# A change to a kernel

A Trainium2 kernel in Tile. Each change is traced through the code before it is run; then its result is given, and at the end why.

## The inputs

From the reference program:

~~~python
D_MODEL = 1024
BATCH = 1
SEQ = 256
DEPTH = 2
PLE_DIM = 256
N_EVEN = (DEPTH + 1) // 2
N_ODD = DEPTH // 2
DA_HEADS = 4
DA_HEAD_DIM = 64
DA_V_DIM = 2 * DA_HEAD_DIM
DA_QK_WIDTH = DA_HEADS * 2 * DA_HEAD_DIM
DA_WIDTH = DA_HEADS * DA_V_DIM
ROPE_THETA = 500000.0
ROT_DIM = DA_HEAD_DIM // 4
Q_BLOCK = 128
SC_WIDTH = 512
SC_WIDTH_CONV = 3
EVEN_IN_WIDTH = 3 * DA_QK_WIDTH // 2 * 2 // 2 * 0 + DA_QK_WIDTH * 2 + DA_WIDTH + 3 * SC_WIDTH
GM_WIDTH = D_MODEL
GM_GROUPS = 8
GM_GROUP_CH = GM_WIDTH // GM_GROUPS
GM_CHUNK = 128
D_FF = 2816
N_EXPERTS = 8
TOP_K = 2
MOE_BLOCK = 256
RMS_EPS = 1e-6
LN_EPS = 1e-5
HEAD_DIM = 64
D_MIX = D_MODEL
N_MIXERS = 4
N_GROUP_HEADS = D_MIX // (N_MIXERS * HEAD_DIM)
QB = 128
NEG = -1e30
TINY = 1e-30
BIG = 1e9
SWA_HEADS = N_GROUP_HEADS
SWA_KV_HEADS = 2
SWA_WINDOW = 128
MLA_HEADS = N_GROUP_HEADS
MLA_Q_RANK = 3 * D_MODEL // 16
MLA_KV_RANK = D_MODEL // 8
MLA_NOPE = 64
MLA_ROPE = 32
MLA_V = 64
ROPE_THETA_2 = 10000.0
NSA_CMP_LEN = 32
def setup_inputs(seed=0):
    out = dict(first_inputs(seed))
    for name, value in second_inputs(seed + 1).items():
        if name != "x":
            out[name + "_2"] = value
    return out
def setup_inputs(seed=0):
    import zlib
    import numpy as np
    out = dict(_drawn_inputs(seed))
    spreads = {}
    factors = {'ln_ple': 3.44,
     'c_ln_b': 4.944,
     'norm_mix_g_2': 8.0,
     'norm_mlp_g_2': 4.542,
     'b_ada_2': 2.674,
     'swa_sinks_2': 28.112,
     'mla_q_norm_g_2': 8.0,
     'mla_kv_norm_g_2': 8.0,
     'nsa_cmp_pos_k_2': 8.0,
     'nsa_cmp_pos_v_2': 31.15,
     'nsa_cmp_k_w1_2': 4.334,
     'nsa_cmp_k_w2_2': 4.198,
     'final_norm_g_2': 8.293}
    for name, (base, spread) in spreads.items():
        noise = np.random.default_rng([zlib.crc32(name.encode()), seed]).standard_normal(out[name].shape)
        drawn = base * np.exp(spread * noise) if base else spread * noise
        out[name] = jnp.asarray(drawn.astype(out[name].dtype))
    for name, factor in factors.items():
        out[name] = (out[name] * factor).astype(out[name].dtype)
    return out
~~~

## The kernel

This version passes the check below. Parts that the changes do not touch are left out, as marked.

~~~python
import contextlib
import math
import concourse.bass as bass
import concourse.tile as tile
from concourse import mybir
F32 = mybir.dt.float32
F32R = mybir.dt.float32r
BF = mybir.dt.bfloat16
I32 = mybir.dt.int32
U32 = mybir.dt.uint32
AF = mybir.ActivationFunctionType
OP = mybir.AluOpType
AX = mybir.AxisListType
PSUM = bass.MemoryType.PSUM
T = 256
D = 1024
KD = 8
DFF = 2816
NE = 8
NL = 4
# ... lines 21 to 26 left out
def _flat(ap):
    n = len(ap.shape)
# ... lines 29 to 33 left out
def experts():
    ch = []
    for f in range(6):
        for nm, w in (("m1", "moe_w1"), ("m3", "moe_w3")):
            if f < 5:
                for h in range(2):
                    ch.append(((nm, f, h), [128, 4, 512], w, 512 * h, 512, 512 * f, 512))
            else:
                ch.append(((nm, f, 0), [128, 8, 256], w, 0, D, 512 * f, 256))
        for h in range(2 if f < 5 else 1):
# ... lines 44 to 50 stand in the diff
    if f < 2:
        return [(nm, e, 2 * f + n, h) for h in range(2) for n in range(2)]
    return [(nm, e, 4, 0), (nm, e, 5, 0), (nm, e, 4, 1)]
def down_keys(e, f):
    if e < NL:
        return [("m2", e, f, h) for h in range(2 if f < 5 else 1)]
    return [("m2", e, 2 * f + n, h) for n in range(2) for h in range(2 if 2 * f + n < 5 else 1)]
def stream():
    ch = []
    def pack(key, nm, i, parts):
        ch.append((key, [128, KD, sum(n for _, n in parts)], [(nm, i, 0, D, c, n) for c, n in parts]))
    def cols(key, nm, i, c0, n=256):
        pack(key, nm, i, [(c0, n)])
    def rows(key, nm, i, r0, n=256):
        ch.append((key, [128, n // 128, D], [(nm, i, r0, n, 0, D)]))
# ... lines 66 to 86 left out
    for n in range(len(steps) + 1):
        keys = up_keys("m1", *steps[n]) + up_keys("m3", *steps[n]) if n < len(steps) else []
        keys += down_keys(*steps[n - 1]) if n else []
# ... lines 90 to 93 left out
    for l in range(2):
        for n, parts in enumerate((
# ... lines 96 to 98 left out
            pack((f"c{n}", l), "w_in_2", (l,), parts)
# ... lines 100 to 107 left out
def lay_out(inputs):
    import numpy as np
    ch = [c for c in stream() if c[2]]
    out = np.empty(sum(128 * s[1] * s[2] for _, s, _ in ch), np.float32)
    o = 0
    for _, shape, blocks in ch:
        n = 128 * shape[1] * shape[2]
        to = out[o:o + n].reshape(2, 128, shape[1] // 2, shape[2])
        c = 0
        for nm, i, r0, nr, c0, nc in blocks:
            w = inputs[nm][i][r0:r0 + nr, c0:c0 + nc]
            to[..., c:c + nc] = w.reshape(2, shape[1] // 2, 128, nc).transpose(0, 2, 1, 3)
# ... lines 120 to 122 left out
def lay_out_experts(inputs):
# ... lines 124 to 126 left out
    for n, (_, shape, nm, r0, nr, c0, nc) in enumerate(ch):
        w = inputs[nm][0, :, r0:r0 + nr, c0:c0 + nc].reshape(NE, 2, shape[1] // 2, 128, nc)
        out[:, 2 * n:2 * n + 2] = w.transpose(0, 1, 3, 2, 4).reshape(NE, 2, 128, 1024)
    return out
class Halves:
    def __init__(self, t):
        self.t, self.h = t, t[0].shape[1]
        self.shape = [128, self.h * len(t), t[0].shape[2]]
# ... lines 135 to 137 left out
class Prog:
    def __init__(self, tc, a, st, look=2, raw=3, dbg=None):
        self.tc, self.nc, self.a, self.st = tc, tc.nc, a, st
        self.dbg = dbg or {}
        self.look, self.nraw = look, raw
# ... lines 143 to 145 left out
    def pool(self, name, bufs=1, **k):
        return self.st.enter_context(self.tc.tile_pool(name=name, bufs=bufs, **k))
    def big(self, name, shape, dt=F32):
        return self.p8.tile(shape, dt, tag="B8", name=name)
    def psum(self, tag, name, shape=(128, 512), dt=F32):
        if tag not in self.banks:
            tag = "ac"
        pool = self.pm if tag in ("mm", "st") else self.pp
        return pool.tile(list(shape), dt, tag=tag, name=name, bufs=self.banks[tag])
    def mm(self, name, shape=(128, 512), dt=F32):
        return self.psum("mm", name, shape, dt)
    def ac(self, name, shape=(128, 512), dt=F32):
        return self.psum("ac", name, shape, dt)
# ... lines 159 to 167 left out
    def add(self, gen, follows=False):
        self.bgq.append((gen, follows))
# ... lines 170 to 178 left out
    def bg(self, n=1):
        for _ in range(n):
# ... lines 181 to 185 left out
            if self.bgq and len(self.active) < self.cap:
                g = self.bgq.pop(0)[0]
                try:
                    next(g)
                    self.active.append(g)
# ... lines 191 to 195 left out
    def plan(self):
        self.ch = stream()
        off = 0
        self.at = []
        for _, shape, blocks in self.ch:
            self.at.append(off)
            if blocks:
                off += 128 * shape[1] * shape[2]
        self.at_key = {c[0]: n for n, c in enumerate(self.ch)}
        self.at_expert = {c[0]: n for n, c in enumerate(experts())}
        self.i_load = self.i_split = self.i_get = 0
# ... lines 207 to 216 stand in the diff
        return self.ch[i][2] is None and self.ch[i][0][1] >= NL
    def packed(self, i, h):
        key, shape, blocks = self.ch[i]
        if blocks is None:
            n, src = 2 * self.at_expert[key[:1] + key[2:]] + h, self.a["moe"]
# ... lines 222 to 224 left out
        n = shape[1] * shape[2] // 2
        src = self.a["stream"]
        return bass.AP(tensor=src.tensor, offset=src.offset + self.at[i] + 128 * n * h, ap=[[n, 128], [1, n]])
    def _load(self):
        i = self.i_load
        _, shape, _ = self.ch[i]
        n = shape[1] // 2
        if self.extra:
            r = [x.rearrange("p (k n) -> p k n", k=n) for x in self.extra.pop(0)]
        else:
            home = next((x for x in self.homes if x["free"] and x["ok"](i)), None)
            if home is None:
                return False
            home["free"] -= 1
# ... lines 239 to 245 stand in the diff
        self.i_load += 1
        return True
    def leave(self, i):
        if i in self.at_home:
            self.at_home.pop(i)["free"] += 1
    def half(self, raw):
        nc = self.nc
        hi = self.p_hi.tile(raw.shape, F32R, tag="hi", name="hi")
        lo = self.p_lo.tile(raw.shape, F32R, tag="lo", name="lo")
        with self.after(*self.hold):
            nc.scalar.activation(hi, raw, AF.Copy)
            nc.vector.tensor_sub(lo, raw, hi.bitcast(F32))
        return hi, lo
    def _split(self, first=()):
        i = self.i_split
        raws = self.raws.pop(i)
        if self.plain(i):
            self.parts[i] = Halves(raws)
        else:
            hl = list(first) + [self.half(r) for r in raws[len(first):]]
            self.parts[i] = tuple(Halves([x[n] for x in hl]) for n in range(2))
            self.leave(i)
        self.i_split += 1
    def fill(self):
# ... lines 270 to 279 stand in the diff
            self._split()
            self.fill()
    def get(self, key):
        i = self.i_get
        assert self.ch[i][0] == key, (self.ch[i][0], key)
        self.fill()
        while self.i_split <= i:
            self._split()
            self.fill()
        self.i_get += 1
        if self.plain(i):
            self.got.append(i)
        return self.parts.pop(i)
# ... lines 293 to 295 left out
    def hilo(self, hi, lo, src):
        self.nc.scalar.activation(hi, src, AF.Copy)
        self.nc.vector.tensor_sub(lo, src, hi.bitcast(F32))
    def rsqrt(self, out, ss, inv_n, eps):
        nc = self.nc
        t = self.p_s.tile(list(ss.shape), F32, tag="rq1", name="rqt", bufs=1)
        ms = self.p_s.tile(list(ss.shape), F32, tag="rq2", name="rqm", bufs=1)
# ... lines 303 to 305 left out
    def newton(self, out, t, ms):
        nc = self.nc
        y = self.p_s.tile(list(ms.shape), F32, tag="rq4", name="rqy", bufs=1)
# ... lines 309 to 312 left out
    def mmT(self, ps, w, x, j, nk=KD, start=True, m=128):
# ... lines 314 to 322 left out
    def mmX(self, ps, x, w, tb, c0=0, nc_=256):
# ... lines 324 to 328 left out
        for k in range(KD):
            for p, q in ((xhi, whi), (xhi, wlo), (xlo, whi)):
                nc.tensor.matmul(ps, p[:, k, t], q[:, k, c0:c0 + nc_], start=n == 0, stop=n == 3 * KD - 1,
                                 skip_group_check=True)
                n += 1
    def xt(self, name, n=T):
        return self.p_x.tile([128, KD, n], F32R, tag="X", name=name)
    def out_pair(self, i, h):
# ... lines 337 to 339 left out
        ps = self.ac("oTp", (128, 2, 2, 128))
# ... lines 341 to 344 left out
        self.final.append(ps)
# ... lines 346 to 349 left out
        for b in range(2):
            for n, ps in enumerate(self.final):
# ... lines 352 to 359 left out
    def begin_x(self, g=None, sh=None, g2=None):
# ... lines 361 to 364 left out
        hi, lo = self.xt("xhi", n), self.xt("xlo", n)
        if sh is not None:
            self.nc.gpsimd.memset(hi[:, :, T + 1:].bitcast(F32), 0.0)
            self.nc.gpsimd.memset(lo[:, :, T + 1:].bitcast(F32), 0.0)
            self.hilo(hi[:, :, T], lo[:, :, T], sh)
        if g2 is not None:
            gg = self.p_s.tile([128, KD], F32, tag="gg", name="gg", bufs=1)
            self.nc.vector.tensor_mul(gg, g, g2)
            g = gg
        self.nx = (hi, lo, g, g2)
# ... lines 375 to 380 left out
    def prep_x(self, i, h):
        nc = self.nc
        hi, lo, g, _ = self.nx
        for j in range(2):
            k = 2 * i + j
            last = (nc.scalar.activation(hi[:, k, 0:T], h[:, j], AF.Identity, scale=g[:, k:k + 1]),
# ... lines 387 to 418 left out
    def get_r(self):
        nc = self.nc
        ssq = self.psum("st", "ssq", (128, 2, 2))
        for n, sq in enumerate(self.sqs):
# ... lines 423 to 443 left out
    def spread(self, rc):
        nc = self.nc
        dg = self.p_s.tile([128, 2, 128], F32, tag="diag", name="diag")
        ps = self.psum("st", "rsp", (128, T))
# ... lines 448 to 452 left out
        if self.nx[0].shape[2] > T:
# ... lines 454 to 457 left out
    def finish(self, i, ps, gate=None):
# ... lines 459 to 467 left out
    def outproj(self, keys, x, nxt, gate=None):
        for i in range(4):
# ... lines 470 to 472 left out
            ps = self.mm("op", (128, 2, T))
# ... lines 474 to 479 left out
    def ffn(self, nf, up, dkey, nxt, gate=None):
        acc = [self.ac(f"y{i}", (128, 2, T)) for i in range(4)]
        G = {}
        def down(f):
# ... lines 484 to 489 left out
            for dt in range(KD):
# ... lines 491 to 509 left out
        ghi = self.p_ph.tile([128, 2, T], F32R, tag="ghi", name="ghi", bufs=2)
        glo = self.p_ph.tile([128, 2, T], F32R, tag="glo", name="glo", bufs=2)
        return ghi, glo
    def setup(self):
        nc, a = self.nc, self.a
        self.p_c = self.pool("const")
# ... lines 516 to 524 stand in the diff
    def setup2(self):
        nc, a, c = self.nc, self.a, self.p_c
        self.hT = c.tile([128, KD, T], F32, name="hT")
        for i in range(4):
            nc.sync.dma_start(self.hT[:, 2 * i:2 * i + 2], a["xT"][:, 2 * i:2 * i + 2])
        self.sv = c.tile([128, 224], F32, name="sv_sb")
        nc.scalar.dma_start(self.sv, a["vec"])
        self.svo = dict(VEC)
# ... lines 533 to 549 left out
        for i in range(4):
            last = self.prep_x(i, self.hT[:, 2 * i:2 * i + 2])
            if i == 2:
                with self.after(*last):
                    h = self.half(self.raws[0][0])
# ... lines 555 to 559 left out
        self.first = last
# ... lines 561 to 598 left out
    def rope_tables(self, pos, freqs, nm):
# ... lines 600 to 602 left out
        for i, f in enumerate(freqs):
# ... lines 604 to 628 left out
    def rope(self, t1, t2, cos, sin, shape, pool, nm):
        nc = self.nc
        u = [pool.tile(list(shape), F32, tag=f"{nm}{i}", name=f"{nm}{i}") for i in range(4)]
# ... lines 632 to 637 left out
    def ple_proj(self, l):
        nc, a = self.nc, self.a
        pt, hi, lo = self.pt
# ... lines 641 to 649 left out
    def ple(self, l, nxt):
# ... lines 651 to 657 left out
        for i in range(4):
# ... lines 659 to 666 left out
            sg = self.p_ph.tile([128, 2, T], F32, tag="sg", name="sg", bufs=2)
# ... lines 668 to 698 left out
        ps = self.psum("st", "adaps", (128, 6, 8))
# ... lines 700 to 704 left out
        for _ in range(n):
# ... lines 706 to 808 left out
        ps = self.ac("onT", (128, 2, T))
# ... lines 810 to 835 left out
    def softmax(self, s, ps, op, dist, scale, nm, sm, sink=None):
# ... lines 837 to 848 left out
        ps = self.psum("pT", "pTp", (128, 384))
# ... lines 850 to 852 left out
    def da_head(self, h, qp, kT, v, oA):
        nc, p = self.nc, self.p_ph
        S = []
# ... lines 856 to 875 left out
        ps = self.ptrans(E[0], "w")
# ... lines 877 to 902 left out
    def gm_mixer(self):
# ... lines 904 to 906 left out
        v = self.big("gv", [128, 2, 1024])
        u = self.big("gu", [128, KD, T])
        xhi, xlo = self.xt("ghi8"), self.xt("glo8")
        sums = p.tile([128, 2, 4], F32, name="lns")
        for i in range(4):
            w = self.get(("cin", 4 + i))
            ps = self.mm("cv", (128, 2, 256))
# ... lines 914 to 922 left out
        def ln():
            mu = p.tile([128, 2], F32, name="lnmu")
            nc.vector.tensor_reduce(mu, sums, axis=AX.X, op=OP.add)
# ... lines 926 to 940 left out
        for i in range(4):
            w = self.get(("cin", i))
            ps = self.mm("cu", (128, 2, T))
# ... lines 944 to 949 left out
        for i in range(4):
            ps = self.ac("vs", (128, 2, 2, 128))
# ... lines 952 to 963 left out
    def moe(self, nxt):
        nc, a = self.nc, self.a
        p = self.p_ph
        rw = p.tile([128, 512], F32, tag="mg", name="rw", bufs=2)[:, :KD * NE].rearrange("p (k e) -> p k e", e=NE)
        nc.scalar.dma_start(rw, a["router_w"][0].rearrange("(k p) e -> p k e", p=128))
        rwh = p.tile([128, KD, NE], F32R, name="rwh")
        rwl = p.tile([128, KD, NE], F32R, name="rwl")
# ... lines 971 to 981 left out
        xtk = [self.xt(f"xtk{q}").rearrange("p (s b k) t -> p s b (k t)", s=2, b=2) for q in range(2)]
        def rows(s, b, q, f):
            ps = self.ac("xtp", (128, 512), F32R)
            for j in range(4):
                nc.tensor.transpose(ps[:, 128 * j:128 * j + 128], x[s][:, 4 * q + j, 128 * b:128 * b + 128],
                                    self.identr)
            return f(xtk[q][:, s, b], ps.bitcast(F32))
        def act(out, ps):
            return nc.scalar.activation(out, ps, AF.Copy)
        for s in range(2):
# ... lines 992 to 1000 stand in the diff
        self.mmT(lg, (rwh, rwl), x, 0, m=NE)
        lgs = p.tile([128, 512], F32, tag="mg", name="lgs", bufs=2)[:NE, :T]
        nc.vector.tensor_copy(lgs, lg)
        lp = self.mm("lg", (128, 2, NE))
        for b in range(2):
# ... lines 1006 to 1023 left out
        rk = self.mm("rk", (128, 3, NE))
# ... lines 1025 to 1040 left out
        nc.vector.tensor_reduce(place, w8, axis=AX.X, op=OP.add)
# ... lines 1042 to 1044 left out
        def placed(out, x):
            nc.vector.tensor_mul(w8, Pm, x[:, None, :].to_broadcast(sq))
            return nc.vector.tensor_reduce(out, w8, axis=AX.X, op=OP.add)
# ... lines 1048 to 1051 left out
        first = None
        over = p.tile([128, NE], F32, name="over")
        placed(over, cnt)
        nc.vector.tensor_scalar(over[:, NL:], over[:, NL:], 64.0, None, op0=OP.add)
        ovm = p.tile([128, 1], F32, name="ovm")
        nc.vector.tensor_reduce(ovm, over, axis=AX.X, op=OP.max)
# ... lines 1058 to 1067 left out
        def gates():
# ... lines 1069 to 1082 left out
            ghl = p.tile([128, 2, NE, 4], F32R, name="ghl", tag="ghl", bufs=1)
            self.hilo(ghl[:, :, :, 0], ghl[:, :, :, 1], gp)
            self.hilo(ghl[:, :, :, 2], ghl[:, :, :, 3], self.rc[:, :, None].to_broadcast([128, 2, NE]))
            return ghl
        io64 = p.tile([128, 2, 64], F32, name="io64")
        nc.gpsimd.iota(io64, pattern=[[0, 2], [1, 64]], base=0, channel_multiplier=0,
                       allow_small_or_imprecise_dtypes=True)
        io64 = io64.rearrange("p a b -> p (a b)")
        def slots(es, off=0, io=io8):
            S = p.tile([128, 2, len(es), 128], F32R, tag="ST" if off else "S", name="S", bufs=2 if off else 1)
            for n, e in enumerate(es):
                for b in range(2):
                    if off:
                        nc.vector.tensor_scalar(S[:, b, n], io, float(off), rks[:, b, e:e + 1], op0=OP.add,
                                                op1=OP.is_equal)
                    else:
                        nc.vector.tensor_scalar(S[:, b, n], io, rks[:, b, e:e + 1], None, op0=OP.is_equal)
            return S
        def slotsT(S, es, ghl):
            m = len(es)
            ST = p.tile([128, m, T], F32R, tag="ST", name="ST", bufs=2)
            pg = self.psum("st", "gsp", (128, m, 2, 2))
            for n, e in enumerate(es):
                for b in range(2):
                    nc.tensor.matmul(pg[:, n].rearrange("p a b -> p (a b)"), S[:, b, n], ghl[:, b, e],
                                     start=b == 0, stop=b == 1)
            gs = p.tile([128, m, 2], F32, tag="gs", name="gs", bufs=2)
            nc.vector.tensor_reduce(gs, pg, axis=AX.X, op=OP.add)
            for n0 in range(0, m, 2):
                n1 = min(n0 + 2, m)
                ps = self.ac("STp", (128, 2, T), F32R)
                for n in range(n0, n1):
                    for b in range(2):
# ... lines 1116 to 1159 stand in the diff
                    for b in range(2):
                        nc.tensor.matmul(ps, xtk[k // 4][:, s, b, 128 * (k % 4):128 * (k % 4) + 128], S[:, b, :, 0:64],
                                         start=s == 0 and b == 0, stop=s == 1 and b == 1)
                if k % 2:
                    nc.scalar.activation(g[:, k], ps, AF.Copy)
                else:
                    nc.vector.tensor_copy(g[:, k], ps)
                yield
            q = slotsT(S, es, ghl[0])
            for n, e in enumerate(es):
                xg[e] = g[:, :, n]
                sg[e] = q[0][:, n], q[1][:, n]
        for _ in gather(0):
            pass
        steps = moe_steps()
        G, Y = {}, {}
        def up(e, f, prev):
            n = 512 if f < 5 else 256
            H = []
            for nm in ("m1", "m3"):
                if nm == "m3" and prev:
                    gtrans(*prev)
                ps = self.mm("H", (128, 512))
                m = 0
                if e < NL:
                    g = xg[e]
                    for key in up_keys(nm, e, f):
                        whi, wlo = self.get(key)
                        for k in range(whi.shape[1]):
# ... lines 1189 to 1193 left out
                else:
                    g = xg[e]
                    keys = up_keys(nm, e, f)
                    w = {}
                    for h in range(2):
                        for key in keys[2 * h:2 * h + 2]:
                            w[key[2] % 2, key[3]] = self.get(key)
                        for k in range(4 * h, 4 * h + 4):
                            for q in range(2):
                                x = w.get((q, h)) if (q, h) in w else w[q, 0]
                                kk = k % x.shape[1]
                                c = x.shape[2]
                                nc.tensor.matmul(ps[64 * q:64 * q + 64, :c], g[:, k], x[:, kk], start=k == 0,
                                                 stop=k == KD - 1, skip_group_check=True)
# ... lines 1208 to 1210 left out
                H.append(ps)
            gs = sg[e][1]
            t = p.tile([128, 512], F32, tag="mg", name="mg", bufs=2)
            for z, c in ((slice(0, 128), n),) if e < NL or f < 2 else ((slice(0, 64), 512), (slice(64, 128), 256)):
                nc.scalar.activation(t[z, :c], H[0][z, :c], AF.Silu, scale=gs[z, 1:2])
                nc.vector.scalar_tensor_tensor(t[z, :c], H[1][z, :c], gs[z, 1:2], t[z, :c], op0=OP.mult, op1=OP.mult)
            G[e, f] = t
        GT = {}
        def gtrans(e, f):
            t = G.pop((e, f))
            ps = self.psum("gT", "gTp", (128, 4, 128))
            if e < NL:
# ... lines 1223 to 1225 left out
                hi = p.tile([128, 4, 128], F32R, tag="gth", name="gth", bufs=2)
                lo = p.tile([128, 4, 128], F32R, tag="gtl", name="gtl", bufs=2)
                self.hilo(hi[:, :nf], lo[:, :nf], ps[:, :nf])
                GT[e, f] = hi, lo
# ... lines 1230 to 1240 left out
        def down(e, f):
            if e < NL:
                hi, lo = GT.pop((e, f))
                if f == 0:
                    Y[e] = [self.psum("Y", "Y0", (128, 512)), self.psum("Y", "Y1", (128, 512))]
                for h, key in enumerate(down_keys(e, f)):
                    whi, wlo = self.get(key)
                    for q in range(2):
                        for k in range(2):
                            kk = 2 * h + k
                            for i, (l, r) in enumerate(((hi, whi), (hi, wlo), (lo, whi))):
                                nc.tensor.matmul(Y[e][q], l[:, kk], r[:, k, 512 * q:512 * q + 512],
# ... lines 1253 to 1257 left out
            if f == 0:
                Y[e] = self.psum("Y", "Ys", (128, 512))
            for key in down_keys(e, f):
                w = self.get(key)
                n = key[2] % 2
                for k in range(2):
                    kk = 2 * key[3] + k
                    for q in range(2):
                        nc.tensor.matmul(Y[e][64 * q:64 * q + 64], gt[:, kk, 64 * n:64 * n + 64],
# ... lines 1267 to 1270 left out
        def combine(e):
            yh = p.tile([128, D], F32R, tag="yh", name="yh", bufs=1)
            yl = p.tile([128, D], F32R, tag="yl", name="yl", bufs=1)
            y = Y.pop(e)
            ST, gs = sg[e]
            for q in range(2):
                sl = slice(512 * q, 512 * q + 512)
                t = p.tile([128, 512], F32, tag="mg", name="yg", bufs=2)
                nc.scalar.activation(t, y[q], AF.Identity, scale=gs[:, 0:1])
                self.hilo(yh[:, sl], yl[:, sl], t)
            yield
            for i in range(4):
                ps = self.ac("sc", (128, 2, T))
                for j in range(2):
                    k = 2 * i + j
                    for s, yy in enumerate((yh, yl)):
                        nc.tensor.matmul(ps[:, j], yy[:, 128 * k:128 * k + 128], ST, start=s == 0, stop=s == 1)
                h = self.hT[:, 2 * i:2 * i + 2]
                nc.vector.tensor_add(h, h, ps)
                yield
        def combine_plain(e):
            t = p.tile([128, 512], F32, tag="yh", name="ys", bufs=1)
            ST, gs = sg[e]
            ST = ST.bitcast(F32)
# ... lines 1295 to 1301 stand in the diff
                        z = slice(64 * q, 64 * q + 64)
                        nc.tensor.matmul(P[q][:, j], t[z, c:c + 128], ST[z], start=True, stop=True)
                for q in range(2):
                    h = self.hT[:, 4 * q + 2 * i:4 * q + 2 * i + 2]
                    nc.vector.tensor_add(h, h, P[q])
                if e == NE - 1:
                    if i == 0:
                        self.begin_x(*nxt)
                    for n in ((0,), (1, 2, 3))[i]:
                        self.prep(n)
                yield
# ... lines 1313 to 1324 stand in the diff
        for _ in combine_plain(NE - 1):
            pass
    def moe_rest(self, xtk, cni, eidi, slots, slotsT, gates):
        nc, a, tc = self.nc, self.a, self.tc
        p = self.p_ph
# ... lines 1330 to 1332 left out
        with tc.If(n > 128):
            xg = [p.tile([128, 4, 128], F32, tag="gtl", name="xg2", bufs=2) for _ in range(2)]
            W = [self.p_x.tile([128, 2048], F32, tag="X", name="w2") for _ in range(2)]
            Y = [self.psum("Y", "Y20"), self.psum("Y", "Y21")]
            H = [self.mm("H20"), self.mm("H21")]
            gT = self.mm("gT2", (128, 4, 128))
# ... lines 1339 to 1342 left out
            ghl = gates()
            nw = 0
            def load(key):
                nonlocal nw
                i = self.at_key[key]
                w = W[nw % 2]
                nw += 1
                for h in range(2):
                    nc.sync.dma_start(w[:, 1024 * h:1024 * h + 1024], self.packed(i, h))
                return w.rearrange("p (k n) -> p k n", k=self.ch[i][1][1])
            for e, off in [(e, 128) for e in range(NL)] + [(e, o) for e in range(NL, NE) for o in (64, 192)]:
                S = slots((e,), off)
                ST, gs = slotsT(S, (e,), ghl)
                P = [self.ac("P20"), self.ac("P21")]
                for i in range(2):
                    for j in range(4):
                        for s, ps in enumerate(P):
                            for b in range(2):
                                nc.tensor.matmul(ps[:, 128 * j:128 * j + 128], xtk[i][:, s, b, 128 * j:128 * j + 128],
                                                 S[:, b, 0], start=b == 0, stop=b == 1)
                    o = xg[i].rearrange("p a b -> p (a b)")
                    nc.vector.tensor_copy(o, P[0])
                    nc.vector.tensor_add(o, o, P[1])
                for f in range(6):
                    n = 512 if f < 5 else 256
                    for ps, nm in zip(H, ("m1", "m3")):
                        kk = 0
                        for h in range(n // 256):
                            w = load((nm, e, f, h))
                            for k in range(w.shape[1]):
                                nc.tensor.matmul(ps[:, :n], xg[kk // 4][:, kk % 4], w[:, k], start=kk == 0,
                                                 stop=kk == KD - 1)
                                kk += 1
                    nc.scalar.activation(t[:, :n], H[0][:, :n], AF.Silu, scale=gs[:, 0, 1:2])
                    nc.vector.scalar_tensor_tensor(t[:, :n], H[1][:, :n], gs[:, 0, 1:2], t[:, :n], op0=OP.mult,
# ... lines 1378 to 1381 left out
                    for h in range(n // 256):
                        w = load(("m2", e, f, h))
                        for q in range(2):
                            for k in range(2):
                                nc.tensor.matmul(Y[q], tt[:, 2 * h + k], w[:, k, 512 * q:512 * q + 512],
                                                 start=f == 0 and h == 0 and k == 0, stop=f == 5 and k == 1,
                                                 skip_group_check=True)
                for q in range(2):
                    nc.vector.tensor_scalar(y[q], Y[q], gs[:, 0, 0:1], None, op0=OP.mult)
                for i in range(4):
                    ps = P[i % 2].rearrange("p (a b) -> p a b", a=2)
                    for j in range(2):
                        k = 2 * i + j
                        nc.tensor.matmul(ps[:, j], y[k // 4][:, 128 * (k % 4):128 * (k % 4) + 128], ST[:, 0].bitcast(F32),
# ... lines 1396 to 1398 left out
    def small_weights(self, l):
# ... lines 1400 to 1402 left out
        def ld(nm, shape, src):
            t = p.tile(shape, F32, name=f"{nm}")
# ... lines 1405 to 1415 left out
    def group(self, ps, w, x, c0, m, bias, half=None):
# ... lines 1417 to 1422 left out
    def mix2(self, l):
# ... lines 1424 to 1430 left out
        ahi, alo = self.xt("ohi"), self.xt("olo")
# ... lines 1432 to 1434 left out
        def groups(key, *ms):
# ... lines 1436 to 1438 left out
            for m in ms:
                ps = self.mm("zp", (128, T + 2))
# ... lines 1441 to 1443 left out
                r.append((t, b))
# ... lines 1445 to 1450 left out
        def transposed(z, m, out, row0=0):
            ps = self.ac("zT", (128, 2, 128))
# ... lines 1453 to 1468 left out
        m1 = p.tile([128, T], F32, name="cq1")
# ... lines 1470 to 1472 left out
        ps = self.ac("z1T", (128, 2, 44))
# ... lines 1474 to 1483 left out
        def queries(key, nm, s0):
            t = p.tile([128, 2, T], F32, tag="qz", name=nm, bufs=3)
            for i, (z, b0) in enumerate(groups(key, 128, 128)):
                sc = self.qsc[:, 2 * s0 + i:2 * s0 + i + 1]
# ... lines 1488 to 1553 left out
    def pair(self, po, kt, i, q, k, v, dist, slopes, ahi, alo, sinks=None, gates=None, part=(True, True), scale=None):
        nc, p = self.nc, self.p_ph
        S = [self.psum(t, "S", (128, 384)) for t in ("S", "mm")]
# ... lines 1557 to 1569 left out
        if sinks is not None:
            es = p.tile([128, 2, 2], F32, tag="es", name="es", bufs=2)
# ... lines 1572 to 1584 left out
        for n in range(2):
            pp = self.ptrans(s[n], "w")
            pt.append(p.tile([128, 384], F32, tag="pt", name="pt", bufs=4))
# ... lines 1588 to 1603 left out
    def cmp_pair(self, po, i, q, slopes, ahi, alo, gates):
        nc, p = self.nc, self.p_ph
        assert self.compressed
        S = [self.psum(t, "Sc", (128, 2, 16)) for t in ("S", "mm")]
# ... lines 1608 to 1683 left out
    def mla_pre(self, l, m0, m1, mk_, kpe, ahi, alo):
# ... lines 1685 to 1693 left out
        ps = self.ac("mss", (128, 2, 2))
# ... lines 1695 to 1728 left out
        for h in range(4):
            ps = self.ac("mqT", (128, 512))
# ... lines 1731 to 1737 left out
        self.add_first([self.pair(po, 2, i, [qk[:, h, 0:256] for h in hs], [qk[:, h, 256:512] for h in hs],
                                  [vm[:, :, h] for h in hs], self.mb, None, ahi, alo, scale=96.0 ** -0.5)
                        for i, hs in enumerate(((0, 1), (2, 3)))])
# ... lines 1741 to 1747 left out
    def mlp2(self, l):
# ... lines 1749 to 1751 left out
        def up(f):
            w = self.get(("up", l, f))
            P = []
            for j in range(2):
                ps = self.mm("up", (128, T + 2))
                self.mmT(ps, w, x, 128 * j)
                P.append(ps)
            t = p.tile([128, 2, T], F32, tag="gu", name="gu", bufs=2)
            c = p.tile([128, 2], F32, tag="gc", name="gc", bufs=2)
            for j in range(2):
                nc.vector.tensor_copy(c[:, j:j + 1], P[j][:, T:T + 1])
                nc.vector.tensor_mul(t[:, j], P[j][:, :T], self.r)
# ... lines 1764 to 1770 left out
    def ffn1(self):
        nc = self.nc
        x = self.nx[0:2]
        def up(f):
            H = []
            for nm in ("f1", "f3"):
                w = self.get((nm, f))
                ps = self.mm("H", (128, 2, T))
                for j in range(2):
                    self.mmT(ps[:, j], w, x, 128 * j)
                H.append(ps)
# ... lines 1782 to 1793 left out
    def phase(self, name, nbig, **banks):
        tp = self.tc.tile_pool
        with tp(name="ph_" + name, bufs=1, reuse_waits="tile") as p, \
                tp(name="big_" + name, bufs=nbig, reuse_waits="tile") as p8, \
                tp(name="ps_" + name, bufs=1, space=PSUM, reuse_waits="tile") as pp:
            self.p_ph, self.p8, self.pp = p, p8, pp
            self.banks = dict(mm=3, st=1, ac=4)
            self.banks.update(banks)
            yield
    @contextlib.contextmanager
    def more_raw(self, name, side, n):
        with self.tc.tile_pool(name=name, bufs=2 * n, side=side, reuse_waits="tile") as pool:
            h = self.home(pool, n, ok=lambda i: i < self.i_raw2)
            yield
            assert h["free"] == n
        self.homes.remove(h)
    def build(self):
# ... lines 1811 to 1814 left out
        with self.phase("pre", 1):
            self.setup2()
        with self.phase("da", 2):
# ... lines 1818 to 1820 left out
        with self.tc.tile_pool(name="ada0", bufs=2, reuse_waits="tile") as pool:
            self.adas = self.ada(pool, 0)
            with self.phase("ffn", 1):
                self.ffn1()
            self.dump("h2", self.hT)
            with self.phase("ple0", 1):
                self.ple(0, (self.col("ln_mix", 1),))
            self.dump("h3", self.hT)
            raw2 = self.more_raw("raw2", "right", 2)
            raw2.__enter__()
            with self.phase("gm", 2):
                x = self.gm_mixer()
                self.rows = False
                self.outproj([("cout", i) for i in range(4)], x, (self.col("ln_ffn", 1),))
# ... lines 1835 to 1841 stand in the diff
        with self.phase("ple1", 1):
            self.late_consts()
            self.ple(1, self.mod_in(0, 0) + (self.col("final_norm"),))
        for l in range(2):
            with self.phase(f"m{l}", 2, S=1, oT=1, ac=2):
# ... lines 1847 to 1849 left out
            with self.phase(f"f{l}", 1), self.tc.tile_pool(name=f"ada1{l}", bufs=2, reuse_waits="tile") as pool:
# ... lines 1851 to 1859 left out
def tables(inputs):
# ... lines 1861 to 1869 left out
    r = {
        "stream": lay_out(inputs),
        "moe": lay_out_experts(inputs),
        "vec": vec,
        "xT": inputs["x"][0].T.reshape(KD, 128, T).transpose(1, 0, 2),
# ... lines 1875 to 1887 left out
def kernel(**inputs):
# ... lines 1889 to 1895 left out
    for name, x in ins.items():
        x = _np.ascontiguousarray(x)
        arrays[f"in_{name}_dram"] = x
        args[name] = nc.dram_tensor(f"in_{name}_dram", x.shape, mybir.dt.from_np(x.dtype), kind="ExternalInput").ap()
# ... lines 1900 to 1904 left out
~~~

## The check

Each version is built for the chip and then run in the instruction-level simulator with its race detector on. The run must end, and the outputs must be finite and agree with the reference within bounds. A version can fail by a data race, a semaphore race, a deadlock, NaN or inf, wrong values, a read of memory that it has not written, or a refusal by the build. The simulator fills memory that was never written with NaN and refuses most reads of bytes that still belong to an earlier tile. Tile gives a tile its slot at its first write; tiles of one tag take their slots in the order in which the code first writes them, while other ready work may be reordered; a deadlock over slots is found when the kernel is built. The race detector takes semaphore waits and drains, with what follows from them, as order. Queue order serves between TensorE's matmuls and transposes, except in the row-tile case below; on another engine it does not order a compute instruction's write after an earlier compute instruction's read, whatever the distance. It also counts as data races, when nothing orders them, two engines on one PSUM bank and 32-partition quadrant, reads included; two matmuls from different row tiles of one tiling mode into one bank and quadrant; and two Pool instructions in which different Q7 cores both read or both write the same 16 partitions, the cores being counted from each operand's start partition. A wait on an engine's compute instruction covers its earlier compute instructions. Most reads of SBUF or PSUM bytes last written under another tensor's name are refused, padding included.

## Change 1, to the kernel above

~~~diff
--- before.py
+++ after.py
@@ -44,7 +44,16 @@
             ch.append((("m2", f, h), [128, 2, D], "moe_w2", 512 * f + 256 * h, 256, 0, D))
     return ch
 def moe_steps():
-    return [(e, f) for e in range(NL) for f in range(6)] + [(e, f) for e in range(NL, NE) for f in range(3)]
+    a = [(e, f) for e in range(NL) for f in range(6)]
+    b = [(e, f) for e in range(NL, NE) for f in range(3)]
+    r, n = a[:3], 3
+    for i, x in enumerate(b):
+        r.append(x)
+        m = 3 + (len(a) - 3) * (i + 1) // (len(b) - 1)
+        r += a[n:m]
+        n = max(n, m)
+    assert r[-1] == b[-1] and len(r) == len(a) + len(b)
+    return r
 def up_keys(nm, e, f):
     if e < NL:
         return [(nm, e, f, h) for h in range(2 if f < 5 else 1)]
@@ -207,10 +216,8 @@
         self.raws, self.parts = {}, {}
         self.homes, self.at_home, self.extra, self.got = [], {}, [], []
         self.i_raw2 = self.at_key["pple", 1]
-        self.i_plain = self.at_key["m1", NL, 0, 0], self.i_raw2
-        self.i_three = self.at_key[down_keys(NL - 1, 5)[-1]]
-    def home(self, pool, chunks, tag="raw", ok=lambda i: True):
-        r = dict(pool=pool, free=chunks, tag=tag, ok=ok)
+    def home(self, pool, chunks, ok=lambda i: True):
+        r = dict(pool=pool, free=chunks, ok=ok)
         self.homes.append(r)
         return r
     def plain(self, i):
@@ -239,7 +246,7 @@
             self.homes.remove(home)
             self.homes.append(home)
             self.at_home[i] = home
-            r = [home["pool"].tile([128, n, shape[2]], F32, tag=home["tag"], name=f"raw{i}{h}") for h in range(2)]
+            r = [home["pool"].tile([128, n, shape[2]], F32, tag="raw", name=f"raw{i}{h}") for h in range(2)]
         for h in range(2):
             self.nc.sync.dma_start(_flat(r[h]), self.packed(i, h))
         self.raws[i] = r
@@ -270,10 +277,8 @@
         while self.i_load < len(self.ch) and self._load():
             pass
     def may_split(self):
-        if self.i_split not in self.raws or self.plain(self.i_split):
-            return self.i_split in self.raws
-        return len([i for i in self.parts if not self.plain(i)]) < self.look and \
-            not any(x["tag"] != "raw" and x["free"] < x["all"] for x in self.homes if "all" in x)
+        return self.i_split in self.raws and (
+            self.plain(self.i_split) or len([i for i in self.parts if not self.plain(i)]) < self.look)
     def pump(self):
         self.fill()
         while self.i_split < len(self.ch) and self.may_split():
@@ -516,9 +521,6 @@
         self.home(self.pool("raw", 2 * self.nraw), self.nraw)
         self.p_hi = self.pool("hi", 2 * self.look + 2)
         self.p_lo = self.pool("lo", 2 * self.look + 2)
-        for pool, tag in ((self.p_hi, "hi"), (self.p_lo, "lo")):
-            self.home(pool, self.look + 1, tag, lambda i: self.i_get > self.i_three + 1 and i < self.i_plain[1] - 6)
-            self.homes[-1]["all"] = self.look + 1
         self.p_s = self.pool("small", 2)
         self.p_x = self.pool("x", 4)
         self.pm = self.pool("pm", 1, space=PSUM)
@@ -992,9 +994,8 @@
             for b, f in ((0, nc.vector.tensor_copy), (1, act)):
                 rows(s, b, 0, f)
         self.fill()
-        for _ in range(2):
-            t = self.big("xbig", [128, 2048])
-            self.extra.append([t[:, 0:1024], t[:, 1024:2048]])
+        t = self.big("xbig", [128, 2048])
+        self.extra.append([t[:, 0:1024], t[:, 1024:2048]])
         self.extra.append([p.tile([128, D], F32, tag=t, name="x" + t, bufs=1) for t in ("yh", "yl")])
         self.fill()
         lg = self.mm("lgT", (NE, T))
@@ -1116,44 +1117,38 @@
                         nc.tensor.transpose(ps[:, n - n0, 128 * b:128 * b + 128], S[:, b, n], self.identr)
                 nc.vector.tensor_copy(ST[:, n0:n1], ps[:, 0:n1 - n0].bitcast(F32))
             return ST, gs
-        first = slots((0, 1))
+        first = slots((0,))
         self.moe_rest(xtk, cni, eidi, slots, slotsT, gates)
         xg, sg, ghl = {}, {}, []
-        def gather(pair):
-            es = (2 * pair, 2 * pair + 1)
-            S = slots(es) if pair else first
+        def gather(e):
+            S = slots((e,)) if e else first
             last = [None, None]
-            if pair % 2:
-                g = [self.big("xgh", [128, KD, 2, 128], F32R), self.big("xgl", [128, KD, 2, 128], F32R)]
-            else:
-                g = [self.xt(n).rearrange("p k (e t) -> p k e t", e=2) for n in ("xgh", "xgl")]
-            for i in range(4):
+            g = self.p_x.tile([128, 2, KD, 128], F32R, tag="X", name="xg")
+            for i in range(2):
                 for s in range(2):
-                    ps = self.psum("ac" if s or pair else "mm", "xgp", (128, 2, 256))
-                    for j in range(2):
+                    ps = self.psum("ac" if s or e else "mm", "xgp", (128, 4, 128))
+                    for j in range(4):
                         for b in range(2):
-                            k = 2 * i + j
-                            nc.tensor.matmul(ps[:, j], xtk[k // 4][:, s, b, 128 * (k % 4):128 * (k % 4) + 128], S[:, b],
+                            nc.tensor.matmul(ps[:, j], xtk[i][:, s, b, 128 * j:128 * j + 128], S[:, b, 0],
                                              start=b == 0, stop=b == 1)
-                    o = g[s][:, 2 * i:2 * i + 2].rearrange("p a b c -> p a (b c)")
+                    o = g[:, s, 4 * i:4 * i + 4]
                     if s:
                         last[0] = nc.scalar.activation(o, ps, AF.Copy)
                     else:
                         last[1] = nc.vector.tensor_copy(o, ps)
                     yield
-            if not pair:
+            if not e:
                 with self.after(*last):
                     ghl.append(gates())
-            q = slotsT(S, es, ghl[0])
-            for n, e in enumerate(es):
-                xg[e] = [x[:, :, n] for x in g]
-                sg[e] = q[0][:, n], q[1][:, n]
+            ST, gs = slotsT(S, (e,), ghl[0])
+            xg[e] = g[:, 0], g[:, 1]
+            sg[e] = ST[:, 0], gs[:, 0]
         def gather_plain():
             es = range(NL, NE)
             n = len(es)
             S = slots(es, io=io64)
             yield
-            g = self.p_x.tile([128, KD, n, 64], F32, tag="X", name="xs")
+            g = self.big("xs", [128, KD, n, 64])
             for k in range(KD):
                 ps = self.ac("xgp", (128, n, 64))
                 for s in range(2):
@@ -1295,7 +1290,7 @@
             nc.scalar.activation(t, Y.pop(e), AF.Identity, scale=gs[:, 0:1])
             yield
             for i in range(2):
-                P = [self.ac("sc", (128, 2, T)) for _ in range(2)]
+                P = [self.psum(t, "sc", (128, 2, T)) for t in ("ac", "mm")]
                 for j in range(2):
                     c = 256 * i + 128 * j
                     for q in range(2):
@@ -1313,12 +1308,14 @@
         for n, (e, f) in enumerate(steps):
             prev = steps[n - 1] if n else None
             up(e, f, prev)
-            if e < NL and e % 2 and f == 1:
-                self.add(gather(e // 2 + 1) if e < NL - 1 else gather_plain())
+            if n == 0:
+                self.add(gather_plain())
+            if e < NL - 1 and f == 1:
+                self.add(gather(e + 1))
             if prev:
                 down(*prev)
-                if f == 0:
-                    self.add((combine if e <= NL else combine_plain)(e - 1))
+                if prev == (prev[0], 5 if prev[0] < NL else 2):
+                    self.add((combine if prev[0] < NL else combine_plain)(prev[0]))
         gtrans(*steps[-1])
         down(*steps[-1])
         self.drain()
@@ -1835,7 +1832,7 @@
                 self.rows = True
                 self.mods(32)
         self.dump("h4", self.hT)
-        with self.more_raw("raw3", "left", 1), self.phase("moe", 2, Y=2, ac=2):
+        with self.more_raw("raw3", "left", 2), self.phase("moe", 1, Y=3, ac=1):
             self.moe((self.col("ln_ple", 1),))
         raw2.__exit__(None, None, None)
         self.dump("h5", self.hT)
~~~

### Trace

1. The diff, in order:
 - `moe_steps`: interleaves 12 plain steps (experts 4-7) with 24 split steps (experts 0-3).
 - `plan`, `home`, `_load`, `may_split`, `setup`: the hi/lo pools stop serving as raw homes, and `i_plain` and `i_three` go.
 - `moe` extras: one `xbig` (tag `B8`) instead of two.
 - `gather(e)`: one expert at a time; xg is `p_x` tag `X`, [128,2,8,128]; PSUM is `ac`, or `mm` for e=0, s=0.
 - `gather_plain`: its `g` moves from `X` to `B8`.
 - `combine_plain`: its two banks become one `ac` and one `mm`.
 - main loop: `gather_plain` is added at n=0, `gather(e+1)` at f==1, and combine after the last down.
 - phase: `raw3` 1 to 2 chunks, `B8` bufs 2 to 1, `Y` 2 to 3, `ac` 2 to 1.

2. Step order. r starts with (0,0),(0,1),(0,2). For i=0, m = 3+21//11 = 4, giving (4,0),(0,3). For i=1, m = 3+42//11 = 6, giving (4,1),(0,4),(0,5). For i=2, m=8, giving (4,2),(1,0),(1,1). For i=10, m=24. For i=11, `a[24:25]` is empty, so (7,2) is last and the assert holds. `stream` iterates over steps in lines partly left out, with `up_keys` and `down_keys` as the loop uses them, so `get`'s key assert closes as far as printed.

3. Homes. `home(pool, n, ok=...)` in `more_raw` fits the new signature, and so does `self.home(self.pool("raw", ...), self.nraw)`. `plain` tests `self.ch[i][0][1] >= NL`, not `i_plain`. Uses in left-out lines cannot be checked.

4. Space. A raw chunk is two 4 KiB halves, so `raw3` adds 8 KiB. `B8` holds 8*256*4 = 8 KiB, so one fewer subtracts 8 KiB. The new xg is 2*8*128*4 = 8 KiB, the `X` size. Tag `S` keeps the four-expert maximum of 4 KiB. The net is zero. PSUM is mm 3 + st 1 + Y 3 + ac 1 = 8 banks, which the Trainium skill's PSUM page gives as the total. No overflow appears.

5. `Y=3`. Interleaving keeps Y[0] (two banks) and one plain bank open together, three in all. At n=9, up(1,0) runs and then down(4,2). Y[1] opens at n=10, needing the banks that combine(0) reads. That chain passes through combine(0), taken up in step 9.

6. `B8` with one buffer. `xbig` takes one streamed chunk; `xs` then waits for that chunk's split. If `nraw` is 3 and two chunks are already split, homes hold 3+2+2 = 7, so `xbig` gets chunk index 9, m2(0,0) h=1. The hi pool has 2*2+2 = 6 halves, three chunks, so chunk 9's hi waits for chunk 6, m3(0,1) h=0. Chunk 6's matmuls write `mm` and need no `ac`. Under these counts no cycle closes here; the exact counts rest on left-out lines.

7. Now `ac=1`. Which code holds two `ac` tiles at once? `psum` says `if tag not in self.banks: tag = "ac"`. The moe banks are mm, st, ac and Y, so `gT` also lands in `ac`. `rows` uses one `ac` tile per call and reads it out before the next. `slotsT` makes one `STp` per pair of experts, copied out at once. `combine` makes one `sc` at a time. `combine_plain` was rewritten to one `ac` plus one `mm`. These hold one each.

8. `moe_rest` is not touched by the diff and is called right after `first = slots((0,))`. Inside `with tc.If(n > 128)`, which is scheduled at build whether or not it is taken, it has:
 `P = [self.ac("P20"), self.ac("P21")]`.
 First trip, e=0, i=0, j=0: s=0 writes P20 and takes the only `ac` slot; s=1 then writes P21, whose first write needs a second slot. Could P20 be released by then? P20 is read afterwards by `nc.vector.tensor_copy(o, P[0])`, written again at i=1, and written again in the output loop by `ps = P[i % 2].rearrange(...)`. That last write uses `y`, scaled from `Y[q]`, which comes from `xg[i]`, which needs `nc.vector.tensor_add(o, o, P[1])`. So P20's release depends on P21's data, and P21's first write depends on P20's release. The cycle is closed. Before the change `ac=2` gave each its bank. An unseen line would have to alter `self.banks` to escape this; the printed ones do not.

9. Independent of that, tag `ST` in the main loop: `ST = p.tile([128, m, T], F32R, tag="ST", name="ST", bufs=2)`. gather(0) takes one slot, read last in combine(0). `gather_plain` needs another, read last in combine_plain(7), and gather(1), added after up(0,1), needs one too: three in all. It must finish before up(1,0) at n=9, which reads `xg[e]`. combine(0) is added only at n=8, after down(0,5), behind gather(1). So, if its tile is the third, `STp` of gather(1) fills the sole `ac` bank, and its copy to ST waits for combine(0)'s last matmul. combine(0) needs its `sc` tiles in `ac`, behind `STp`. If gather(1) is emitted early, the gT tiles of (0,2) to (0,5) are behind it too. If gather_plain and gather(1) swap order, the third tile is the plain one and the wait is the same. Tag `gs`, also `bufs=2`, has the same three lifetimes. Before the change, pair 0, pair 1 and the plain group took ST in that order, and the plain group was added at (3,1), after combine(1) had been queued at (2,0).

10. Remaining places. `ghl` is appended in gather(0), which is drained by `for _ in gather(0)`, so `gather_plain` finds it. `combine_plain`'s P in `ac` and `mm` are written by TensorE and read by VectorE, legal for both. Within each bank, K halves `z` alternate by q: P[0] takes rows 0-63 only and P[1] rows 64-127 only, so no bank sees two row tiles. The gather's `[128,4,128]` fp32 PSUM tile is 2 KiB, one bank. `S[:, b, 0]` is 128 columns, matching `ps[:, j]`. The operands are legal.

11. Weighing. Step 8 is a slot cycle inside a block that is always built, independent of the data and of background scheduling. Step 9 is a second cycle of the same kind in the main loop. Both are slot waits that the build detects before any simulation, so value, race and unwritten-read questions are not reached. The forecast is a deadlock over PSUM slots, met first for P20/P21 in `moe_rest`.

Verdict before the run: it deadlocks (chance of passing: 4 in 100).

### Result

The version deadlocked.

~~~text
DeadlockException: Deadlock detected!
Tile S_5859 (needed by I-5860, InstTensorScalarPtr from kernel.py::1097) is waiting for a slot of tag 'ST' of pool 'ph_moe' (bufs=2); all of that tag's slots are held by ST_5551, S_5548.
Tile P21_5562 (needed by I-5565, InstMatmult from kernel.py::1358) is waiting for a slot of tag 'ac' of pool 'ps_moe' (bufs=1); all of that tag's slots are held by P20_5561.
If the tiles on a line above must be live at the same time, raise bufs= for their tag or give some of them another tag.
  line 1898, in kernel: with tile.TileContext(nc) as tc:
~~~

## Trying a fix

Steps 8 and 9 found both faults. `P21_5562` lacks an `ac` slot (bufs=1, held by `P20_5561`); `S_5859` is the next trip's `slots`, stalled behind `ST_5551` and `S_5548`. `P21` can take the third `Y` bank; the plain group's `ST` and `gs` need separate tags.

~~~diff
--- before.py
+++ after.py
@@ -1102,5 +1102,5 @@
         def slotsT(S, es, ghl):
             m = len(es)
-            ST = p.tile([128, m, T], F32R, tag="ST", name="ST", bufs=2)
+            ST = p.tile([128, m, T], F32R, tag="ST" if m == 1 else "STq", name="ST", bufs=2 if m == 1 else 1)
             pg = self.psum("st", "gsp", (128, m, 2, 2))
             for n, e in enumerate(es):
@@ -1108,5 +1108,5 @@
                     nc.tensor.matmul(pg[:, n].rearrange("p a b -> p (a b)"), S[:, b, n], ghl[:, b, e],
                                      start=b == 0, stop=b == 1)
-            gs = p.tile([128, m, 2], F32, tag="gs", name="gs", bufs=2)
+            gs = p.tile([128, m, 2], F32, tag="gs" if m == 1 else "gsq", name="gs", bufs=2 if m == 1 else 1)
             nc.vector.tensor_reduce(gs, pg, axis=AX.X, op=OP.add)
             for n0 in range(0, m, 2):
@@ -1311,5 +1311,5 @@
             if n == 0:
                 self.add(gather_plain())
-            if e < NL - 1 and f == 1:
+            if e < NL - 1 and f == 3:
                 self.add(gather(e + 1))
             if prev:
@@ -1351,5 +1351,5 @@
                 S = slots((e,), off)
                 ST, gs = slotsT(S, (e,), ghl)
-                P = [self.ac("P20"), self.ac("P21")]
+                P = [self.ac("P20"), self.psum("Y", "P21")]
                 for i in range(2):
                     for j in range(4):
~~~

`Y20`, `Y21` and `P21` fill the three `Y` slots. `ST` shrinks to two 1 KiB slots beside one of 4 KiB for `STq`, 6 KiB against 8. Starting `gather(e + 1)` at f==3 keeps it from sharing tag `S` and the single `ac` bank with an unfinished `gather_plain`. `xs` still waits for the chunk in `xbig`, and background emission rests on left-out lines, so a hidden slot cycle remains the main risk; passing is somewhat likelier than not. Chance of passing: 62 in 100.

The patched version passed the check.

The run confirms the patch as a whole; it cures the fault (not run on a chip). The first sentence of the try goes too far: the message shows step 8's fault alone. Its `ST` line follows from that one, since `S_5548` is still to be read by the matmuls into P21. No hunk ran alone: the `STq` and `gsq` slots rest on step 9's count, and `f == 3` on a guess at how left-out lines interleave generators. That hunk may add more order than needed: `gather(1)` joins the queue at n=4, not n=1.

## Why change 1 failed

The deciding rule is that a tile keeps its slot until its last use, so two tiles live at once need two slots; it comes from the message. Before the change `ac=2` gave P20 and P21 a bank each; with `ac=1` P21 waits for P20's slot, while P20's last use needs data that comes through P21.

For the main loop the same rule counts three `ST` lifetimes. Before, the plain group took its `ST` tile only after `combine(1)` had been queued. No run has shown a cycle in the main loop.

On a chip. The build stops while the instructions are being ordered, so no program exists and nothing reaches a chip.

The trace in hindsight. Step 8 decided it, and the message names the same two tiles.

Recounted: 3+21//11 = 4, 3+252//11 = 25, mm 3 + st 1 + Y 3 + ac 1 = 8.

Step 9 named a second fault in the main loop: three `ST` lifetimes (gather(0), plain group, gather(1)) on `bufs=2`. The message's `ST` line is not that one; its waiting tile is an `S`, which comes from `slots((e,), off)` in `moe_rest`. Whether step 9's cycle closes was not run alone. The patched version does not have it, since `STq` and `gsq` give the plain group its own slots.

Steps 2, 3 and 6 leaned on left-out lines; step 6's counts also on an assumed number of split chunks. The pass shows that no cycle closes through `xbig` and `xs` in the patched version, but it does not confirm those counts.

To carry over. When the buffer count of a tag is lowered, in PSUM or in SBUF, look through every function that uses the tag, untouched and conditional ones included, for more tiles of it that must be live at once than the new count gives slots.
